# Wider row pitch for the a_hi/a_lo operand buffers, with the sq, zs and zw scratch buffers re-homed in SBUF

A Trainium2 kernel in raw Bass, reviewed for correctness before it was run.

## The reference

~~~python
import jax, jax.numpy as jnp
from jax import lax
import numpy as np
D_MODEL = 2048
BATCH = 1
SEQ = 256
DEPTH = 2
DEC_BATCH = 8
DEC_SEQ = 1
PAST_LEN = 2048
PAGE_SIZE = 128
RET_HEADS = 8
RET_HEAD_DIM = 128
RET_WIDTH = RET_HEADS * RET_HEAD_DIM
CONV_CH = D_MODEL - RET_WIDTH
MIX_WIDTH = RET_WIDTH + CONV_CH
CONV_K = 31
P_DIM = 256
RET_CHUNK = 128
ROPE_BASE = 10000.0
EPS = 1e-6
IN_COLS = 4 * RET_WIDTH + 3 * CONV_CH
SPLITS = (RET_WIDTH, 2 * RET_WIDTH, 3 * RET_WIDTH, 4 * RET_WIDTH,
          4 * RET_WIDTH + CONV_CH, 4 * RET_WIDTH + 2 * CONV_CH)
kernel_name = "hymba_retention_conformer_step"
def _rms_norm(x, g):
    xf = x.astype(jnp.float32)
    y = xf * lax.rsqrt(jnp.mean(xf * xf, axis=-1, keepdims=True) + EPS)
    return (y * g.astype(jnp.float32)).astype(x.dtype)
def _layer_norm(x, g, b):
    xf = x.astype(jnp.float32)
    mu = jnp.mean(xf, axis=-1, keepdims=True)
    var = jnp.mean(jnp.square(xf - mu), axis=-1, keepdims=True)
    y = (xf - mu) * lax.rsqrt(var + EPS)
    return (y * g.astype(jnp.float32) + b.astype(jnp.float32)).astype(x.dtype)
def _rope(x, pos):
    half = RET_HEAD_DIM // 2
    inv = ROPE_BASE ** (-jnp.arange(half, dtype=jnp.float32) / half)
    ang = pos.astype(jnp.float32)[:, None] * inv[None, :]
    cos = jnp.cos(ang)[None, :, None, :]
    sin = jnp.sin(ang)[None, :, None, :]
    xf = x.astype(jnp.float32)
    x1, x2 = xf[..., :half], xf[..., half:]
    return jnp.concatenate([x1 * cos - x2 * sin, x1 * sin + x2 * cos], axis=-1)
def _log_gamma():
    return jnp.log1p(-jnp.exp2(-5.0 - jnp.arange(RET_HEADS, dtype=jnp.float32)))
def _retention_chunk(q, k, v, S, log_g):
    L = q.shape[2]
    idx = jnp.arange(L, dtype=jnp.float32)
    rel = idx[:, None] - idx[None, :]
    decay = jnp.where(rel >= 0, jnp.exp(log_g[:, None, None] * jnp.maximum(rel, 0.0)), 0.0)
    scores = jnp.einsum('bhid,bhjd->bhij', q, k) * decay[None]
    o_intra = jnp.einsum('bhij,bhjv->bhiv', scores, v)
    cross_decay = jnp.exp(log_g[:, None] * (idx[None, :] + 1.0))
    o_cross = jnp.einsum('bhid,bhdv->bhiv', q, S) * cross_decay[None, :, :, None]
    k_decay = jnp.exp(log_g[:, None] * (L - 1.0 - idx[None, :]))
    S_new = (jnp.exp(log_g * L)[None, :, None, None] * S
             + jnp.einsum('bhjd,bhjv->bhdv', k * k_decay[None, :, :, None], v))
    return o_intra + o_cross, S_new
def _retention(q, k, v, S0):
    B, H, L, _ = q.shape
    chunk = RET_CHUNK if L % RET_CHUNK == 0 else L
    nc = L // chunk
    log_g = _log_gamma()
    def blocks(t):
        return t.reshape(B, H, nc, chunk, t.shape[-1]).transpose(2, 0, 1, 3, 4)
    def step(S, qkv):
        qc, kc, vc = qkv
        o, S = _retention_chunk(qc, kc, vc, S, log_g)
        return S, o
    S, o = lax.scan(step, S0, (blocks(q), blocks(k), blocks(v)))
    o = o.transpose(1, 2, 0, 3, 4).reshape(B, H, L, RET_HEAD_DIM)
    return o, S
def _mixer(h, S0, buf0, pos, w_in, w_out, g_ret, w_dw, b_dw, g_cn, b_cn, w_pw2, b_pw2):
    Bsz, L, _ = h.shape
    z = h @ w_in
    q, k, v, g_r, a, b, g_c = jnp.split(z, SPLITS, axis=-1)
    heads = lambda t: t.reshape(Bsz, L, RET_HEADS, RET_HEAD_DIM)
    q = _rope(heads(q), pos)
    k = _rope(heads(k), pos) * (RET_HEAD_DIM ** -0.5)
    vf = heads(v).astype(jnp.float32)
    tr = lambda t: t.transpose(0, 2, 1, 3)
    o, S = _retention(tr(q), tr(k), tr(vf), S0.astype(jnp.float32))
    o = tr(o)
    mu = jnp.mean(o, axis=-1, keepdims=True)
    var = jnp.mean(jnp.square(o - mu), axis=-1, keepdims=True)
    o = ((o - mu) * lax.rsqrt(var + EPS)).reshape(Bsz, L, RET_WIDTH) * g_ret.astype(jnp.float32)
    ret_out = o.astype(h.dtype) * jax.nn.silu(g_r)
    u = a * jax.nn.sigmoid(b)
    full = jnp.concatenate([buf0.astype(u.dtype), u], axis=1)
    c = lax.conv_general_dilated(full, w_dw[:, None, :].astype(u.dtype), (1,), 'VALID',
                                 dimension_numbers=('NWC', 'WIO', 'NWC'),
                                 feature_group_count=CONV_CH) + b_dw
    c = jax.nn.silu(_layer_norm(c, g_cn, b_cn))
    c = c @ w_pw2 + b_pw2
    conv_out = c * jax.nn.silu(g_c)
    m = jnp.concatenate([ret_out, conv_out], axis=-1) @ w_out
    return m, S.astype(h.dtype), full[:, -(CONV_K - 1):]
def _trunk(x, p, S_all, buf_all, pos, w_in, w_out, g_ret, w_dw, b_dw, g_cn, b_cn,
           w_pw2, b_pw2, g_pre, g_post, w_ple, g_ple, w_ple_gate):
    new_S, new_buf = [], []
    for i in range(DEPTH):
        hn = _rms_norm(x, g_pre[i])
        m, S, buf = _mixer(hn, S_all[i], buf_all[i], pos, w_in[i], w_out[i], g_ret[i],
                           w_dw[i], b_dw[i], g_cn[i], b_cn[i], w_pw2[i], b_pw2[i])
        h = x + _rms_norm(m, g_post[i])
        e = _rms_norm(p[i] @ w_ple[i], g_ple[i])
        x = h + jax.nn.sigmoid(h @ w_ple_gate[i]) * e
        new_S.append(S)
        new_buf.append(buf)
    return x, jnp.stack(new_S), jnp.stack(new_buf)
def setup_inputs(seed: int = 0) -> dict:
    key = jax.random.key(seed)
    ks = jax.random.split(key, 24)
    f32 = jnp.float32
    nrm = lambda k, shape, s: jax.random.normal(k, shape, f32) * s
    gain = lambda k, shape: 1.0 + 0.02 * jax.random.normal(k, shape, f32)
    return {
        "x_prompt": nrm(ks[0], (BATCH, SEQ, D_MODEL), 1.0),
        "x_sample": nrm(ks[1], (DEC_BATCH, DEC_SEQ, D_MODEL), 1.0),
        "state_ret": nrm(ks[2], (DEPTH, DEC_BATCH, RET_HEADS, RET_HEAD_DIM, RET_HEAD_DIM), 0.05),
        "state_conv": nrm(ks[3], (DEPTH, DEC_BATCH, CONV_K - 1, CONV_CH), 0.5),
        "p_prompt": nrm(ks[4], (DEPTH, BATCH, SEQ, P_DIM), 1.0),
        "p_sample": nrm(ks[5], (DEPTH, DEC_BATCH, DEC_SEQ, P_DIM), 1.0),
        "w_in": nrm(ks[6], (DEPTH, D_MODEL, IN_COLS), D_MODEL ** -0.5),
        "w_out": nrm(ks[7], (DEPTH, MIX_WIDTH, D_MODEL), MIX_WIDTH ** -0.5),
        "g_ret": gain(ks[8], (DEPTH, RET_WIDTH)),
        "w_dw": nrm(ks[9], (DEPTH, CONV_K, CONV_CH), CONV_K ** -0.5),
        "b_dw": nrm(ks[10], (DEPTH, CONV_CH), 0.01),
        "g_cn": gain(ks[11], (DEPTH, CONV_CH)),
        "b_cn": nrm(ks[12], (DEPTH, CONV_CH), 0.01),
        "w_pw2": nrm(ks[13], (DEPTH, CONV_CH, CONV_CH), CONV_CH ** -0.5),
        "b_pw2": nrm(ks[14], (DEPTH, CONV_CH), 0.01),
        "g_pre": gain(ks[15], (DEPTH, D_MODEL)),
        "g_post": gain(ks[16], (DEPTH, D_MODEL)),
        "w_ple": nrm(ks[17], (DEPTH, P_DIM, D_MODEL), P_DIM ** -0.5),
        "g_ple": gain(ks[18], (DEPTH, D_MODEL)),
        "w_ple_gate": nrm(ks[19], (DEPTH, D_MODEL, D_MODEL), D_MODEL ** -0.5),
    }
def reference(x_prompt, x_sample, state_ret, state_conv, p_prompt, p_sample, w_in, w_out,
              g_ret, w_dw, b_dw, g_cn, b_cn, w_pw2, b_pw2, g_pre, g_post, w_ple, g_ple,
              w_ple_gate):
    weights = (w_in, w_out, g_ret, w_dw, b_dw, g_cn, b_cn, w_pw2, b_pw2,
               g_pre, g_post, w_ple, g_ple, w_ple_gate)
    Bp, Lp, _ = x_prompt.shape
    S0_p = jnp.zeros((DEPTH, Bp, RET_HEADS, RET_HEAD_DIM, RET_HEAD_DIM), x_prompt.dtype)
    buf0_p = jnp.zeros((DEPTH, Bp, CONV_K - 1, CONV_CH), x_prompt.dtype)
    pos_p = jnp.arange(Lp, dtype=jnp.int32)
    y_prompt, state_ret_prompt, state_conv_prompt = _trunk(
        x_prompt, p_prompt, S0_p, buf0_p, pos_p, *weights)
    Ls = x_sample.shape[1]
    pos_s = PAST_LEN + jnp.arange(Ls, dtype=jnp.int32)
    y_sample, state_ret_sample, state_conv_sample = _trunk(
        x_sample, p_sample, state_ret, state_conv, pos_s, *weights)
    return (y_prompt, y_sample, state_ret_prompt, state_conv_prompt,
            state_ret_sample, state_conv_sample)
_drawn_inputs = setup_inputs
def setup_inputs(seed=0):
    import zlib
    import numpy as np
    out = dict(_drawn_inputs(seed))
    spreads = {}
    factors = {'g_ret': 52.244,
     'b_dw': 4.937,
     'g_cn': 75.985,
     'b_cn': 151.718,
     'b_pw2': 103.993,
     'g_post': 8.339,
     'g_ple': 13.16}
    for name, (base, spread) in spreads.items():
        noise = np.random.default_rng([zlib.crc32(name.encode()), seed]).standard_normal(out[name].shape)
        drawn = base * np.exp(spread * noise) if base else spread * noise
        out[name] = __import__('jax').numpy.asarray(drawn.astype(out[name].dtype))
    for name, factor in factors.items():
        out[name] = (out[name] * factor).astype(out[name].dtype)
    return out
~~~

## The kernel before

This version passed the check below.

Parts that the change does not touch are left out, as marked.

~~~python
import numpy as np
import concourse.bass as bass
from concourse import mybir
from contextlib import ExitStack
F32 = mybir.dt.float32
F32R = mybir.dt.float32r
ACT = mybir.ActivationFunctionType
ALU = mybir.AluOpType
AX = mybir.AxisListType
P = 128
DEPTH, D_MODEL, SEQ, DEC, PAST = 2, 2048, 256, 8, 2048
HEADS, CONV, TAPS, P_DIM = 8, 1024, 31, 256
EPS = 1e-6
R = SEQ + DEC
KT = D_MODEL // P
CT = CONV // P
PT = P_DIM // P
PAD = TAPS - 1
UW = PAD + R
SLAB = KT * P
RING, RAW = 4, 2
T_C, T_H, T_G, T_W, T_O, T_OP, T_T, TILES = 0, 16, 48, 56, 64, 76, 96, 112
S_C, S_H, S_G, S_W, S_O, S_OP, S_T, SLABS = 0, 16, 48, 56, 60, 72, 80, 96
V_PRE, V_POST, V_PLE, V_RET, V_BDW, V_GCN, V_BCN, V_BPW, V_DW = 0, 16, 32, 48, 56, 64, 72, 80, 88
VW = V_DW + CT * TAPS
K_ID, K_TRI, K_COS, K_SIN = 0, P, 2 * P, 2 * P + R
K_KDEC = K_SIN + R
K_GI = K_KDEC + 2 * HEADS
K_GAM = K_GI + 3 * HEADS
K_END = K_GAM + HEADS
K_MASK = K_END + HEADS
KW = K_MASK + DEC
CONV_0, CONV_H0, CONV_C, CONV_1, CONV_2, CONV_3 = 12, 25, 20, 22, 13, 27
TAPS_DONE = CT * TAPS + 3 + 3 * 2 + 2 * 2 + 3 + 2
def constants():
# ... lines 36 to 54 left out
    c[:, K_MASK:K_MASK + DEC] = (row[:, None] % DEC) == np.arange(DEC)[None, :]
    return c
def out_and_ple():
    for j in range(4):
# ... lines 59 to 61 left out
M_DONE, E_DONE = 28, 32
def tile_done_at(l, t):
    return t + (TILES * l + 1)
def bank_free_at(l, pair):
    return pair + (TILES // 2 * l + 1)
def read_out_at(l, pair):
    return pair + (TILES // 2 * l + 2)
class Signals:
    def __init__(self, nc):
        self.vecs_in = nc.alloc_semaphore("vecs_in")
        self.consts_in = nc.alloc_semaphore("consts_in")
        self.x_in = [nc.alloc_semaphore(f"x_in_{g}") for g in range(4)]
        self.p_in = nc.alloc_semaphore("p_in")
        self.convstate_in = nc.alloc_semaphore("convstate_in")
        self.state_in = nc.alloc_semaphore("state_in")
        self.state_out = nc.alloc_semaphore("state_out")
        self.sprompt_out = nc.alloc_semaphore("sprompt_out")
        self.scp_out = nc.alloc_semaphore("scp_out")
        self.scs_out = nc.alloc_semaphore("scs_out")
        self.y_out = nc.alloc_semaphore("y_out")
        self.hi_ready = nc.alloc_semaphore("hi_ready")
        self.lo_ready = nc.alloc_semaphore("lo_ready")
        self.tile_done = nc.alloc_semaphore("tile_done")
        self.xhi_ready = nc.alloc_semaphore("xhi_ready")
        self.xin_ready = nc.alloc_semaphore("xin_ready")
        self.chi_ready = nc.alloc_semaphore("chi_ready")
        self.c_ready = nc.alloc_semaphore("c_ready")
        self.phi_ready = nc.alloc_semaphore("phi_ready")
        self.pin_ready = nc.alloc_semaphore("pin_ready")
        self.rhi_ready = nc.alloc_semaphore("rhi_ready")
        self.ret_ready = nc.alloc_semaphore("ret_ready")
        self.cohi_ready = nc.alloc_semaphore("cohi_ready")
        self.cout_ready = nc.alloc_semaphore("cout_ready")
        self.hhi_ready = nc.alloc_semaphore("hhi_ready")
        self.h_ready = nc.alloc_semaphore("h_ready")
        self.sq_ready = nc.alloc_semaphore("sq_ready")
        self.sq_used = nc.alloc_semaphore("sq_used")
        self.sum_done = nc.alloc_semaphore("sum_done")
        self.stat_scaled = nc.alloc_semaphore("stat_scaled")
        self.stat_rs = nc.alloc_semaphore("stat_rs")
        self.diag_ready = nc.alloc_semaphore("diag_ready")
        self.bcast_done = nc.alloc_semaphore("bcast_done")
        self.bcast_read = nc.alloc_semaphore("bcast_read")
        self.small_set = nc.alloc_semaphore("small_set")
        self.consts_set = nc.alloc_semaphore("consts_set")
        self.pad_set = nc.alloc_semaphore("pad_set")
        self.rfac_step = nc.alloc_semaphore("rfac_step")
        self.tanh_ready = nc.alloc_semaphore("tanh_ready")
        self.u_ready = nc.alloc_semaphore("u_ready")
        self.ust_ready = nc.alloc_semaphore("ust_ready")
        self.tap_done = nc.alloc_semaphore("tap_done")
        self.sconv_step = nc.alloc_semaphore("sconv_step")
        self.gc_ready = nc.alloc_semaphore("gc_ready")
        self.ln_summed = nc.alloc_semaphore("ln_summed")
        self.mean_done = nc.alloc_semaphore("mean_done")
        self.ln_centered = nc.alloc_semaphore("ln_centered")
        self.ln_squared = nc.alloc_semaphore("ln_squared")
        self.ln_scaled = nc.alloc_semaphore("ln_scaled")
        self.silu_ready = nc.alloc_semaphore("silu_ready")
        self.rope_step = nc.alloc_semaphore("rope_step")
        self.rope_done = nc.alloc_semaphore("rope_done")
        self.kv_ready = nc.alloc_semaphore("kv_ready")
        self.stack_hi_ready = nc.alloc_semaphore("stack_hi_ready")
        self.stack_in = nc.alloc_semaphore("stack_in")
        self.scores_done = nc.alloc_semaphore("scores_done")
        self.rows_ready = nc.alloc_semaphore("rows_ready")
        self.p_ready = nc.alloc_semaphore("p_ready")
        self.vbd_ready = nc.alloc_semaphore("vbd_ready")
        self.values_done = nc.alloc_semaphore("values_done")
        self.snew_ready = nc.alloc_semaphore("snew_ready")
        self.sprompt_ready = nc.alloc_semaphore("sprompt_ready")
        self.bn_done = nc.alloc_semaphore("bn_done")
        self.stat_ready = nc.alloc_semaphore("stat_ready")
        self.pool_step = nc.alloc_semaphore("pool_step")
        self.ret_rs = nc.alloc_semaphore("ret_rs")
        self.sample_out_done = nc.alloc_semaphore("sample_out_done")
        self.os_ready = nc.alloc_semaphore("os_ready")
        self.sample_rows_done = nc.alloc_semaphore("sample_rows_done")
        self.og_ready = nc.alloc_semaphore("og_ready")
        self.turn_done = nc.alloc_semaphore("turn_done")
        self.rt_ready = nc.alloc_semaphore("rt_ready")
        self.sg_ready = nc.alloc_semaphore("sg_ready")
        self.h_step = nc.alloc_semaphore("h_step")
        self.e_step = nc.alloc_semaphore("e_step")
        self.gate_step = nc.alloc_semaphore("gate_step")
        self.xnew = nc.alloc_semaphore("xnew")
def build(nc, ctx, x_t, p_t, s_ret, s_conv, vecs_d, consts_d, w_in, w_pw, w_out, w_ple, w_gate,
          y_t, sp_out, scp_out, ss_out, scs_out):
    sb_at = {}
    cursor = [(nc.sbuf_base + 31) // 32 * 32]
    def sb(name, shape, dt=F32, at=None):
        size = int(np.prod(shape[1:])) * 4
        where = cursor[0] if at is None else at
        if at is None:
            cursor[0] = (cursor[0] + size + 31) // 32 * 32
        assert where + size <= nc.sbuf_usable_end, (name, where, size)
        sb_at[name] = (where, where + size)
        return nc.alloc_sbuf_tensor_at(name, shape, dt, offset=where)
    raw = sb("raw", [P, RAW, SLAB])
    whi = sb("whi", [P, RING, SLAB], F32R)
    wlo = sb("wlo", [P, RING, SLAB], F32R)
    a_hi = sb("a_hi", [P, KT, R], F32R)
    a_lo = sb("a_lo", [P, KT, R], F32R)
    b_hi = sb("b_hi", [P, KT, R], F32R)
    b_lo = sb("b_lo", [P, KT, R], F32R)
    c_buf = sb("c_buf", [P, CT, R], at=sb_at["b_hi"][0] + CT * R * 4)
    gc_buf = sb("gc_buf", [P, CT, R], at=sb_at["b_lo"][0] + CT * R * 4)
    c_lo = sb("c_lo", [P, CT, R], F32R, at=sb_at["c_buf"][0])
    x = sb("x", [P, KT, R])
    vecs = sb("vecs", [P, DEPTH, VW])
    cst = sb("cst", [P, KW])
    ones = sb("ones", [P, P])
    ones_mean = sb("ones_mean", [P, P])
    r_x = sb("r_x", [P, R])
    r_t = sb("r_t", [P, R])
    diag = sb("diag", [P, R])
    acc = [sb(f"acc{i}", [P, R]) for i in range(2)]
    sq = sb("sq", [P, 2, R])
    tmp = [sb(f"tmp{i}", [P, R]) for i in range(4)]
    small = sb("small", [P, 192])
    work = cursor[0]
    m_buf = sb("m_buf", [P, KT, R], at=work)
    e_buf = sb("e_buf", [P, KT, R], at=sb_at["m_buf"][1])
    u_buf = sb("u_buf", [P, CT, UW], at=work)
    ln_sq = sb("ln_sq", [P, CT, R], at=work)
    c_hi = sb("c_hi", [P, CT, R], F32R, at=work)
    ust = sb("ust", [P, CT, TAPS, DEC], at=sb_at["u_buf"][1])
    s_new = sb("s_new", [P, DEC * P], at=sb_at["u_buf"][1])
    heads_at = sb_at["ust"][1]
    sprod = sb("sprod", [P, CT // 2, DEC, TAPS], at=heads_at)
    cursor[0] = heads_at
    vbd = sb("vbd", [32, DEC, P], F32R)
    zs = sb("zs", [P, 2, R])
    zw = sb("zw", [P, 2, R])
    qk = sb("qk", [P, 2, R])
    vt = sb("vt", [P, R])
    vrow = sb("vrow", [P, 2 * P])
    krow = sb("krow", [P, 2 * P])
    pmat = sb("pmat", [P, 3 * P])
    stack_cols = sb("stack_cols", [P, 2, 4, DEC], F32R)
    stack = sb("stack", [32, P], F32R)
    og = sb("og", [P, 3, P])
    s_prompt = sb("s_prompt", [P, P])
    gz = sb("gz", [P, R])
    sg = sb("sg", [P, R])
    rt = sb("rt", [P, R])
    qks = sb("qks", [P, 2, DEC])
    vs = sb("vs", [P, DEC])
    os_t = sb("os_t", [P, DEC])
    heads_end = cursor[0]
    cursor[0] = max(heads_end, sb_at["e_buf"][1])
    p_in = sb("p_in", [P, PT, R])
    assert sb_at["sprod"][1] <= sb_at["vbd"][1]
    def sm(name, at, n):
        return small[:, at:at + n]
    st, rs = sm("st", 0, 3), sm("rs", 4, 3)
    rx3, r2 = sm("rx3", 8, 3), sm("r2", 12, 2)
# ... lines 219 to 229 left out
    ps = [nc.alloc_psum_tensor(f"ps{i}", [P, 512], F32) for i in range(8)]
# ... lines 231 to 236 left out
    raw_in = [nc.alloc_semaphore("raw_even_in"), nc.alloc_semaphore("raw_odd_in")]
    acc_free = [nc.alloc_semaphore("acc_even_free"), nc.alloc_semaphore("acc_odd_free")]
    ST_X, ST_LN, ST_M, ST_E = range(4)
    def stat_at(l, k):
        return 4 * l + k + 1
    def spread_at(l, k):
        return 3 * l + {ST_X: 1, ST_M: 2, ST_E: 3}[k]
    def squares_at(l):
        return 4 + 3 * KT * l
    def vec(l, at, n=1):
        return vecs[:, l, bass.ds(at, n)]
    def wide(ap, shape):
        return ap.unsqueeze(1).to_broadcast(shape)
    def rows(t, tile, n=1):
        return t[:, :, :].rearrange("p k r -> p (k r)")[:, bass.ds(tile * R, n * R)]
    block = ctx.enter_context(nc.Block())
    @block.sync
    def _(sp):
        def load(l, slab, j, src, first_row, cols=SLAB, first=False):
            if not first:
                sp.wait_ge(s.lo_ready, slab + (SLABS * l - 1))
            sp.dma_start(raw[:, j % RAW, 0:cols], src[bass.ds(first_row, P), :]).then_inc(raw_in[j % RAW], 16)
        def load_x(g):
            sp.dma_start(x[:, 4 * g:4 * g + 4, :], x_t[:, 4 * g:4 * g + 4, :]).then_inc(s.x_in[g], 16)
        for l in range(DEPTH):
# ... lines 262 to 280 left out
            for j in range(4):
                load(l, S_OP + 2 * j, 2 * j, w_out, P * (16 * l + 12 + j))
                load(l, S_OP + 2 * j + 1, 2 * j + 1, w_ple, P * (4 * l + j), 4 * PT * P)
            with sp.Fori(0, 4) as i:
                for j in range(4):
# ... lines 286 to 295 left out
    def _(pe):
# ... lines 297 to 302 left out
                    k_wait(k)
                if k in among:
                    among[k]()
                w = at + P * k
                hi, lo = operands(k)
                pe.matmul(accum[bank][:, 0:R], whi[:, slot, w:w + P], hi, start=k == 0, stop=False)
                pe.matmul(accum[bank][:, 0:R], whi[:, slot, w:w + P], lo, start=False, stop=False)
                mm = pe.matmul(accum[bank][:, 0:R], wlo[:, slot, w:w + P], hi, start=False, stop=k == k_tiles - 1)
            mm.then_inc(s.tile_done, 1)
        in_a = lambda k: (a_hi[:, k, :], a_lo[:, k, :])
        in_b = lambda k: (b_hi[:, k, :], b_lo[:, k, :])
        in_c = lambda k: (c_hi[:, k, :], c_lo[:, k, :])
        mixed = lambda k: in_b(k) if k < HEADS else in_a(k - HEADS)
        in_p = lambda k: in_a(CT + k)
        def stat_sum(l, k, *bufs):
            for c, (r0, r1) in enumerate(((0, P), (P, 2 * P), (2 * P, R))):
                for buf in bufs:
                    mm = pe.matmul(ps_p[0:r1 - r0, c:c + 1], buf[:, r0:r1], ones[:, 0:1], start=buf is bufs[0],
                                   stop=buf is bufs[-1])
# ... lines 322 to 365 left out
        def ret_turn(l, h):
# ... lines 367 to 369 left out
            pe.transpose(ps_s0[:, 2 * P:R], og[0:DEC, 2, :], cst[0:DEC, K_ID:K_ID + DEC]).then_inc(s.turn_done, 1)
        def three_tiles(l, tile, slab, operands, k_wait, behind):
            for g, t in ((0, 0), (0, 1), (1, 0), (1, 1), (0, 2), (1, 2), (2, 0), (2, 1), (2, 2), (3, 0), (3, 1),
                         (3, 2)):
                if g == 0:
                    pe.wait_ge(acc_free[t % 2], bank_free_at(l, tile // 2))
                    pe.wait_ge(s.lo_ready, slab + (SLABS * l + t + 1))
                for k in range(4 * g, 4 * g + 4):
# ... lines 378 to 388 left out
        def head(l, h, prev, turn):
            for j in range(4):
                among = {}
                if turn and j == 0:
                    among = {15: lambda: ret_turn(l, h - 2)}
                if prev and j == 3:
                    among = {6: lambda: ret_sample_rows(l, h - 1)}
# ... lines 396 to 404 left out
        for l in range(DEPTH):
            if l == 0:
                pe.wait_ge(s.consts_set, 1)
            for j in range(4):
                gemm(l, j // 2, j % 2, S_C + j, j, 0, KT, in_a,
                     k_wait=(lambda k: pe.wait_ge(s.xin_ready, KT * l + k + 1)) if j == 0 else None,
                     among={4: sum_x, 14: lambda: stat_bcast(l,
                             ST_X)} if j == 1 and l else {13: sum_x} if j == 1 else {})
# ... lines 413 to 441 left out
            for j in range(4):
                for e in range(2):
                    gemm(l, (T_W + 2 * j) // 2, e % 2, S_W + j, j, e * CT * P, CT, in_c, fresh=e == 0,
                         k_wait=(lambda k: pe.wait_ge(s.c_ready,
                                                      3 * l + (1, 1, 2, 2, 3, 3, 3,
                                                              3)[k])) if j == 0 and e == 0 else None)
            pe.wait_ge(s.ln_scaled, 2 * l + 2)
            for j in range(4):
                gemm(l, T_O // 2 + j // 2, j % 2, S_O + j, j, 0, KT, mixed,
                     k_wait=(lambda k: pe.wait_ge(s.ret_ready, HEADS * l + k + 2) if k < HEADS
                             else pe.wait_ge(s.cout_ready, CT * l + k - HEADS + 1)) if j == 0 else None)
            with pe.Fori(1, 3) as i:
# ... lines 454 to 465 left out
            def sum_e():
                pe.wait_ge(s.sq_used, squares_at(l) + E_DONE)
                pe.wait_ge(s.bcast_read, spread_at(l, ST_M))
                stat_sum(l, ST_E, acc[3 * l % 2])
            three_tiles(l, T_T, S_T, in_b, lambda k: pe.wait_ge(s.h_ready, 4 * l + k // 4 + 1),
                        {0: sum_e, 3: lambda: stat_bcast(l, ST_E)})
            gemm(l, T_T // 2 + 1, 1, S_T + 3, 3, 0, KT, in_b)
# ... lines 473 to 477 left out
    def _(act):
        def next_hi(l, body, slot, tile, cols=SLAB):
            act.wait_ge(raw_in[slot % RAW], body * 32 + 16 * (SLABS // 2 * l + 3 + slot // 2))
            act.wait_ge(s.tile_done, tile_done_at(l, tile))
            nc.scalar.activation(whi[:, slot, 0:cols], raw[:, slot % RAW, 0:cols], ACT.Copy).then_inc(s.hi_ready, 1)
        def square(n, side, src):
            act.wait_ge(s.sq_used, n - 1)
            nc.scalar.activation(sq[:, side, :], src, ACT.Square).then_inc(s.sq_ready, 1)
        def conv_in(l, i):
            for j in range(4):
# ... lines 488 to 492 left out
                else:
# ... lines 494 to 496 left out
                    nc.scalar.activation(ust_flat[:, bass.ds(ct * (TAPS * DEC) + PAD * DEC, DEC)],
                                         u_flat[:, bass.ds(ct * UW + PAD + SEQ,
                                                           DEC)], ACT.Copy).then_inc(s.ust_ready, 1)
        def ret_rows(l, h):
            kcol = lambda chunk: small[:, bass.ds((h - 1) * 2 + (16 + chunk), 1)]
# ... lines 502 to 504 left out
            nc.scalar.activation(krow[:, P:2 * P], ps_tr[:, 3 * P:4 * P], ACT.Copy, scale=kcol(1))
            nc.scalar.activation(stack[:, :], ps_st[0:32, 0:P], ACT.Copy).then_inc(s.rows_ready, 1)
            for b in range(DEC):
                block_of_b = nc.scalar.activation(vbd[:, b, :], ps_st[0:32, P:2 * P], ACT.Copy,
                                                  scale=cst[0:32, K_MASK + b:K_MASK + b + 1])
            block_of_b.then_inc(s.vbd_ready, 1)
        def ret_prompt_state(l, h):
            n = h + HEADS * l
            act.wait_ge(s.values_done, n)
            act.wait_ge(s.sprompt_out, 16 * n - 15)
            nc.scalar.activation(s_prompt[:, :], ps_tr[:, 0:P], ACT.Copy,
                                 scale=cst[:, bass.ds((h - 1) + K_END, 1)]).then_inc(s.sprompt_ready, 1)
            act.wait_ge(s.sprompt_ready, n)
            act.dma_start(sp_out[bass.ds(n * P - P, P), :], s_prompt[:, :]).then_inc(s.sprompt_out, 16)
        def gate_silu(l, h):
            n = h + HEADS * l
            act.wait_ge(acc_free[1], read_out_at(l, 2 * h + (T_H // 2 - 1)))
            act.wait_ge(s.rt_ready, n)
            nc.scalar.activation(sg[:, :], gz[:, :], ACT.Silu).then_inc(s.sg_ready, 1)
        def head(l, h, prev, turn):
            n = h + HEADS * l
# ... lines 526 to 528 left out
            if prev or l:
                act.wait_ge(s.rope_done, n)
            nc.scalar.activation(zs[:, 0, :], accum[0][:, 0:R], ACT.Copy)
            nc.scalar.activation(zw[0:64, 0, :], accum[0][64:P, 0:R], ACT.Copy)
            nc.scalar.activation(zw[64:P, 0, :], accum[0][0:64, 0:R], ACT.Copy).then_inc(acc_free[0], 1)
            if prev:
                ret_rows(l, h)
            next_hi(l, 4 + h, 0, 4 * h + T_H)
            act.wait_ge(s.tile_done, tile_done_at(l, 4 * h + (T_H + 1)))
            nc.scalar.activation(zs[:, 1, :], accum[1][:, 0:R], ACT.Copy)
            nc.scalar.activation(zw[0:64, 1, :], accum[1][64:P, 0:R], ACT.Copy)
            nc.scalar.activation(zw[64:P, 1, :], accum[1][0:64, 0:R], ACT.Copy).then_inc(acc_free[1], 1)
            if prev:
                ret_prompt_state(l, h)
# ... lines 543 to 547 left out
            act.wait_ge(s.tile_done, tile_done_at(l, 4 * h + (T_H + 2)))
            nc.scalar.activation(vt[:, :], accum[0][:, 0:R], ACT.Copy).then_inc(acc_free[0], 1)
            if prev:
                ret_samples_out(l, h)
            act.wait_ge(s.kv_ready, n + 1)
            nc.scalar.activation(stack_cols[:, 0, 0:2, :], wide(qks[:, 1, :], [P, 2, DEC]), ACT.Copy)
            nc.scalar.activation(stack_cols[:, 1, 0:4:2, :], wide(vs[:, :], [P, 2, DEC]),
                                 ACT.Copy).then_inc(s.stack_hi_ready, 1)
            next_hi(l, 4 + h, 2, 4 * h + (T_H + 2))
            next_hi(l, 4 + h, 3, 4 * h + (T_H + 3))
            if prev:
                state_in(l, h)
        def state_in(l, h):
            n = h + HEADS * l
            act.wait_ge(s.sample_out_done, n)
            act.wait_ge(s.state_out, 16 * n)
            act.dma_start(s_new[:, :], s_ret[bass.ds(n * P, P), :]).then_inc(s.state_in, 16)
        def ret_samples_out(l, h):
            n = h + HEADS * l
            act.wait_ge(s.sample_out_done, n)
            nc.scalar.activation(os_t[:, :], ps_st[:, 2 * P:2 * P + DEC], ACT.Copy).then_inc(s.os_ready, 1)
            act.dma_start(ss_out[bass.ds(n * P - P, P), :], s_new[:, :]).then_inc(s.state_out, 16)
        def ret_normalise(l, h):
            act.wait_ge(s.ret_rs, h + HEADS * l)
# ... lines 572 to 576 left out
        def ret_round(l, h):
            act.wait_ge(s.rt_ready, h + (HEADS * l + 1))
            nc.scalar.activation(rows(b_hi, h - 1), rt[:, :], ACT.Copy).then_inc(s.rhi_ready, 1)
        def channel_silu(l, c):
            act.wait_ge(s.ln_scaled, 2 * l + 1 + c // 4)
            nc.scalar.activation(c_buf[:, c, :], c_buf[:, c, :], ACT.Silu, bias=vec(l, V_BCN + c),
                                 scale=vec(l, V_GCN + c)).then_inc(s.silu_ready, 1)
        u_flat = u_buf[:, :, :].rearrange("p c r -> p (c r)")
        act.dma_start(vecs[:, :, :], vecs_d).then_inc(s.vecs_in, 16)
        act.dma_start(cst[:, :], consts_d).then_inc(s.consts_in, 16)
        def first_hi(j):
            act.wait_ge(raw_in[j % RAW], 16 * (j // RAW + 1))
            nc.scalar.activation(whi[:, j, :], raw[:, j % RAW, :], ACT.Copy).then_inc(s.hi_ready, 1)
        act.wait_ge(s.vecs_in, 16)
        for g in range(4):
            act.wait_ge(s.x_in[g], 16)
            for k in range(4 * g, 4 * g + 4):
                nc.scalar.activation(a_hi[:, k, :], x[:, k, :], ACT.Copy,
                                     scale=vec(0, V_PRE + k)).then_inc(s.xhi_ready, 1)
            if g == 0:
                first_hi(0)
        first_hi(1)
        for g in range(4):
            nc.scalar.activation(e_buf[:, 4 * g:4 * g + 4, :], x[:, 4 * g:4 * g + 4, :],
                                 ACT.Square).then_inc(s.sq_ready, 1)
        first_hi(2)
        first_hi(3)
        for l in range(DEPTH):
# ... lines 605 to 618 left out
            if l:
                act.wait_ge(s.pin_ready, l)
            act.dma_start(p_in[:, :, :], p_t[l, :, :, :]).then_inc(s.p_in, 16)
            head(l, 0, False, False)
            act.wait_ge(s.scs_out, 16 * (l + 1))
# ... lines 624 to 628 left out
            for t in range(CT):
# ... lines 630 to 635 left out
                act.wait_ge(acc_free[t % 2], read_out_at(l, (T_G + t) // 2))
                nc.scalar.activation(gc_buf[:, t, :], tmp[t % 2][:, :], ACT.Silu).then_inc(s.gc_ready, 1)
                if t == 0:
                    ret_rows(l, 8)
# ... lines 640 to 648 left out
                    ret_round(l, 8)
                next_hi(l, 12 + t // 4, t % 4, T_G + t)
                for part, c0, c1 in {4: ((0, 0, 2), (1, 2, 4)), 5: ((2, 4, 8),)}.get(t, ()):
                    for c in range(c0, c1):
                        channel_silu(l, c)
                    act.wait_ge(s.silu_ready, CT * l + c1)
                    nc.scalar.activation(c_hi[:, c0:c1, :], c_buf[:, c0:c1, :], ACT.Copy).then_inc(s.chi_ready, 1)
            act.wait_ge(s.tile_done, tile_done_at(l, T_W - 1))
            act.wait_ge(s.p_in, 16 * (l + 1))
            nc.scalar.activation(a_hi[:, CT:CT + PT, :], p_in[:, :, :], ACT.Copy).then_inc(s.phi_ready, 1)
            for j in range(4):
                for e in range(2):
                    act.wait_ge(acc_free[e], read_out_at(l, T_W // 2 + j))
                    nc.scalar.activation(a_hi[:, 2 * j + e, :], gc_buf[:, 2 * j + e, :],
                                         ACT.Copy).then_inc(s.cohi_ready, 1)
                next_hi(l, 14, j, T_W + 2 * j + 1)
            act.wait_ge(s.state_out, 16 * HEADS * (l + 1))
            act.wait_ge(s.sprompt_out, 16 * HEADS * (l + 1) + 1)
            def tile_out(n, side, dst, gain):
                act.wait_ge(s.tile_done, tile_done_at(l, n + T_O))
                square(n + squares_at(l), side, accum[side][:, 0:R])
                nc.scalar.activation(dst, accum[side][:, 0:R], ACT.Copy, scale=vec(l, gain)).then_inc(acc_free[side], 1)
            def out_body(i, cols=(SLAB,) * 4):
                for j in range(4):
                    tile_out(4 * i + j, j % 2, rows(m_buf, 4 * i + j), 4 * i + (V_POST + j))
                    next_hi(l, 15 + i, j, 4 * i + (T_O + j), cols[j])
            out_cols = (SLAB, 4 * PT * P, SLAB, 4 * PT * P)
            with act.Fori(0, 2) as i:
                out_body(i)
            out_body(2, out_cols)
            for n, (kind, tile, slab, e) in enumerate(out_and_ple(), T_OP - T_O):
                if kind == "m":
                    tile_out(n, n % 2, m_buf[:, tile, :], V_POST + tile)
                else:
                    tile_out(n, n % 2, e_buf[:, tile, :], V_PLE + tile)
                if kind == "e" and e == 3:
                    for j in (slab - 1, slab) if slab < 7 else (slab - 1,):
                        next_hi(l, 18 + j // 4, j % 4, T_O + n, out_cols[j] if j < 4 else SLAB)
            for g in range(4):
                act.wait_ge(s.h_step, 8 * l + (2, 4, 6, 8)[g])
                nc.scalar.activation(b_hi[:, 4 * g:4 * g + 4, :], x[:, 4 * g:4 * g + 4, :],
                                     ACT.Copy).then_inc(s.hhi_ready, 1)
                if g == 1:
                    next_hi(l, 19, 3, T_T - 1)
            def gate_tanh(i, j, bank):
                t = 4 * i + j
                act.wait_ge(s.tile_done, tile_done_at(l, t + T_T))
                if not isinstance(i, int) or t >= 2:
                    act.wait_ge(s.xnew, t + (KT * l - 1))
                nc.scalar.activation(tmp[j % 2][:, :], bank[:, 0:R], ACT.Tanh, scale=0.5).then_inc(acc_free[j % 2], 1)
            def next_x(t, side):
                act.wait_ge(s.xnew, t + (KT * l + 1))
                act.wait_ge(s.sq_used, t + (squares_at(l) + 2 * KT - 1))
                nc.scalar.activation(rows(a_hi, t), rows(x, t), ACT.Copy,
                                     scale=vec(l + 1, t + V_PRE)).then_inc(s.xhi_ready, 1)
                nc.scalar.activation(sq[:, side, :], rows(x, t), ACT.Square).then_inc(s.sq_ready, 1)
            for j in range(4):
                gate_tanh(0, j, first_banks[j])
                if j >= 2 and not last:
                    next_x(j - 2, j % 2)
                next_hi(l, 20, j, j + T_T)
            with act.Fori(1, 3) as i:
                for j in range(4):
# ... lines 712 to 727 left out
    def _(dve):
        v = nc.vector
        dw = lambda l, at: vecs[:, l, bass.ds(at + V_DW, 1)]
        def lo(l, body, slot, cols=SLAB):
            dve.wait_ge(s.hi_ready, body * 4 + (SLABS * l + slot + 1))
            v.tensor_tensor(wlo[:, slot, 0:cols], raw[:, slot % RAW, 0:cols], whi[:, slot, 0:cols].bitcast(F32),
                            ALU.subtract).then_inc(s.lo_ready, 1)
        def x_lo(l, t):
            dve.wait_ge(s.xhi_ready, t + (KT * l + 1))
            v.scalar_tensor_tensor(rows(a_lo, t), rows(x, t), vec(l, t + V_PRE), rows(a_hi, t).bitcast(F32),
                                   ALU.mult, ALU.subtract).then_inc(s.xin_ready, 1)
        def stat_scale(l, k, width):
            dve.wait_ge(s.sum_done, stat_at(l, k))
            v.tensor_scalar(st[:, 0:2], ps_p[:, 0:2], 1.0 / width, EPS, ALU.mult, ALU.add)
            v.tensor_scalar(st[0:DEC, 2:3], ps_p[0:DEC, 2:3], 1.0 / width, EPS, ALU.mult,
                            ALU.add).then_inc(s.stat_scaled, 1)
        def stat_diag(l, k):
            dve.wait_ge(s.stat_rs, stat_at(l, k))
            v.tensor_scalar(diag[:, 0:P], ident, rs[:, 0:1], None, ALU.mult)
# ... lines 747 to 775 left out
        def conv_u(l, ct):
            dve.wait_ge(s.tanh_ready, ct + (CT * l + 1))
            dve.wait_ge(acc_free[1], read_out_at(l, ct))
            v.scalar_tensor_tensor(u_flat[:, bass.ds(ct * UW + PAD, R)], tmp[2][:, :], 1.0, tmp[1][:, :], ALU.add,
                                   ALU.mult).then_inc(s.u_ready, 1)
        def taps(l, done, ct, k0, k1, first, last):
            done = done + TAPS_DONE * l
            even = c_flat[:, bass.ds(ct * R, SEQ)]
            odd = tmp[3][:, 0:SEQ]
            for m in range(first, last):
                src = u_flat[:, bass.ds(ct * UW + (k0 + m), SEQ)]
                w = dw(l, ct * TAPS + (k0 + m))
                if m == 0 and k0 == 0:
                    dve.wait_ge(s.u_ready, ct + (CT * l + 1))
                    v.tensor_scalar(even, src, w, vec(l, ct + V_BDW), ALU.mult, ALU.add).then_inc(s.tap_done, 1)
                elif m == 0:
                    dve.wait_ge(s.tap_done, done)
# ... lines 793 to 861 left out
        def head(l, h, prev, turn, beside):
# ... lines 863 to 877 left out
            dve.wait_ge(s.rope_step, 2 * n + 2)
            v.tensor_tensor(qk[:, :, :], zs[:, :, :], zw[:, :, :], ALU.add).then_inc(s.rope_done, 1)
            beside[1]()
            if turn:
# ... lines 882 to 900 left out
            dve.wait_ge(s.sg_ready, n + 1)
            v.tensor_tensor(gz[:, :], accum[1][:, 0:R], r_x[:, :], ALU.mult).then_inc(acc_free[1], 1)
            lo(l, body, 3)
        def parts(l, segments):
# ... lines 905 to 939 left out
        for l in range(DEPTH):
# ... lines 941 to 972 left out
            conv_0 = parts(l, [segment(0, CONV_0, CONV_H0)])
            samples = (lambda: sample_products(l, 0), lambda: sample_sums(l, 0),
                       lambda: sample_products(l, 1), lambda: sample_sums(l, 1))
            head(l, 0, False, False, [lambda j=j: (samples[j](), conv_0[j]()) for j in range(4)])
            head(l, 1, True, False, parts(l, [segment(0, CONV_H0, TAPS), segment(1, CONV_C, TAPS),
                                              segment(2, CONV_C, TAPS)]))
# ... lines 979 to 1041 left out
            for j in range(4):
                for e in range(2):
                    c = 2 * j + e
                    dve.wait_ge(s.tile_done, tile_done_at(l, T_W + c))
                    v.scalar_tensor_tensor(gc_buf[:, c, :], accum[e][:, 0:R], vec(l, V_BPW + c), gc_buf[:, c, :],
                                           ALU.add, ALU.mult).then_inc(acc_free[e], 1)
                    if e == 0 and j:
                        lo(l, 15, j - 1)
                if j == 0:
                    lo(l, 14, 3)
                    dve.wait_ge(s.phi_ready, l + 1)
                    v.tensor_tensor(a_lo[:, CT:CT + PT, :], p_in[:, :, :], a_hi[:, CT:CT + PT, :].bitcast(F32),
                                    ALU.subtract).then_inc(s.pin_ready, 1)
                for e in range(2):
                    c = 2 * j + e
                    dve.wait_ge(s.cohi_ready, CT * l + c + 1)
                    v.tensor_tensor(a_lo[:, c, :], gc_buf[:, c, :], a_hi[:, c, :].bitcast(F32),
                                    ALU.subtract).then_inc(s.cout_ready, 1)
            lo(l, 15, 3)
            with dve.Fori(0, 2) as i:
                for j in range(4):
                    lo(l, 16 + i, j)
            for body in (18, 19):
                for j in range(4):
                    lo(l, body, j, (SLAB, 4 * PT * P)[j % 2])
            lo(l, 20, 0)
            lo(l, 20, 1)
# ... lines 1069 to 1072 left out
            dve.wait_ge(acc_free[1], read_out_at(l, (T_O + M_DONE) // 2 - 1))
            group = lambda t, g: t[:, 4 * g:4 * g + 4, :]
            def scale_m(g):
                v.tensor_tensor(group(m_buf, g), group(m_buf, g), wide(r_t[:, :], [P, 4, R]),
# ... lines 1077 to 1098 left out
            def gate_mul(t, pair, side):
                dve.wait_ge(acc_free[side], read_out_at(l, pair + T_T // 2))
                v.scalar_tensor_tensor(tmp[2 + side][:, :], tmp[side][:, :], 1.0, rows(e_buf, t), ALU.add,
                                       ALU.mult).then_inc(s.gate_step, 1)
            def gate_add(t, side):
                dve.wait_ge(s.gate_step, t + (KT * l + 1))
                v.tensor_tensor(rows(x, t), rows(x, t), tmp[2 + side][:, :], ALU.add).then_inc(s.xnew, 1)
            def gate_tiles(i, last_body=False):
                e = rows(e_buf, 4 * i, 4).rearrange("p (k r) -> p k r", k=4)
                v.tensor_tensor(e, e, wide(r_t[:, :], [P, 4, R]), ALU.mult).then_inc(s.e_step, 1)
                dve.wait_ge(s.e_step, i + (4 * l + 1))
# ... lines 1110 to 1129 left out
    def _(pool):
        def add_square(n, buf, first):
            pool.wait_ge(s.sq_ready, n + 1)
            pool.wait_ge(s.sq_used, n)
            if first:
                nc.gpsimd.tensor_copy(buf[:, :], sq[:, n % 2, :]).then_inc(s.sq_used, 1)
            else:
                nc.gpsimd.tensor_tensor(buf[:, :], buf[:, :], sq[:, n % 2, :], ALU.add).then_inc(s.sq_used, 1)
        def root(l, k):
            pool.wait_ge(s.stat_scaled, stat_at(l, k))
# ... lines 1140 to 1176 left out
def kernel(x_prompt, x_sample, state_ret, state_conv, p_prompt, p_sample, w_in, w_out, g_ret, w_dw,
# ... lines 1178 to 1221 left out
    args = [nc.dram_tensor(k, w.shape, F32, kind="ExternalInput").ap() for k, w in ins.items()]
    args += [nc.dram_tensor(k, shape, F32, kind="ExternalOutput").ap() for k, shape in outs.items()]
# ... lines 1224 to 1233 left out
~~~

## The change

The change spaces the 264-column tiles of `a_hi` and `a_lo` at a pitch of 320 elements. Every access goes through `0:R` or the new `operand` helper, so only the 264 live columns are touched. To pay for the 7168 extra bytes per partition, `zs` and `zw` move into `gc_buf`, which is idle while the heads run. `sq` moves onto `gz` and `sg`, which are idle while squares are being formed.

~~~diff
--- before.py
+++ after.py
@@ -17,8 +17,9 @@
 PT = P_DIM // P
 PAD = TAPS - 1
 UW = PAD + R
 SLAB = KT * P
+PITCH = 320
 RING, RAW = 4, 2
 T_C, T_H, T_G, T_W, T_O, T_OP, T_T, TILES = 0, 16, 48, 56, 64, 76, 96, 112
 S_C, S_H, S_G, S_W, S_O, S_OP, S_T, SLABS = 0, 16, 48, 56, 60, 72, 80, 96
 V_PRE, V_POST, V_PLE, V_RET, V_BDW, V_GCN, V_BCN, V_BPW, V_DW = 0, 16, 32, 48, 56, 64, 72, 80, 88
@@ -159,10 +160,10 @@
         return nc.alloc_sbuf_tensor_at(name, shape, dt, offset=where)
     raw = sb("raw", [P, RAW, SLAB])
     whi = sb("whi", [P, RING, SLAB], F32R)
     wlo = sb("wlo", [P, RING, SLAB], F32R)
-    a_hi = sb("a_hi", [P, KT, R], F32R)
-    a_lo = sb("a_lo", [P, KT, R], F32R)
+    a_hi = sb("a_hi", [P, KT, PITCH], F32R)
+    a_lo = sb("a_lo", [P, KT, PITCH], F32R)
     b_hi = sb("b_hi", [P, KT, R], F32R)
     b_lo = sb("b_lo", [P, KT, R], F32R)
     c_buf = sb("c_buf", [P, CT, R], at=sb_at["b_hi"][0] + CT * R * 4)
     gc_buf = sb("gc_buf", [P, CT, R], at=sb_at["b_lo"][0] + CT * R * 4)
@@ -175,9 +176,8 @@
     r_x = sb("r_x", [P, R])
     r_t = sb("r_t", [P, R])
     diag = sb("diag", [P, R])
     acc = [sb(f"acc{i}", [P, R]) for i in range(2)]
-    sq = sb("sq", [P, 2, R])
     tmp = [sb(f"tmp{i}", [P, R]) for i in range(4)]
     small = sb("small", [P, 192])
     work = cursor[0]
     m_buf = sb("m_buf", [P, KT, R], at=work)
@@ -190,10 +190,10 @@
     heads_at = sb_at["ust"][1]
     sprod = sb("sprod", [P, CT // 2, DEC, TAPS], at=heads_at)
     cursor[0] = heads_at
     vbd = sb("vbd", [32, DEC, P], F32R)
-    zs = sb("zs", [P, 2, R])
-    zw = sb("zw", [P, 2, R])
+    zs = sb("zs", [P, 2, R], at=sb_at["gc_buf"][0])
+    zw = sb("zw", [P, 2, R], at=sb_at["zs"][1])
     qk = sb("qk", [P, 2, R])
     vt = sb("vt", [P, R])
     vrow = sb("vrow", [P, 2 * P])
     krow = sb("krow", [P, 2 * P])
@@ -203,8 +203,9 @@
     og = sb("og", [P, 3, P])
     s_prompt = sb("s_prompt", [P, P])
     gz = sb("gz", [P, R])
     sg = sb("sg", [P, R])
+    sq = sb("sq", [P, 2, R], at=sb_at["gz"][0])
     rt = sb("rt", [P, R])
     qks = sb("qks", [P, 2, DEC])
     vs = sb("vs", [P, DEC])
     os_t = sb("os_t", [P, DEC])
@@ -248,8 +249,10 @@
     def wide(ap, shape):
         return ap.unsqueeze(1).to_broadcast(shape)
     def rows(t, tile, n=1):
         return t[:, :, :].rearrange("p k r -> p (k r)")[:, bass.ds(tile * R, n * R)]
+    def operand(t, tile):
+        return t[:, :, :].rearrange("p k r -> p (k r)")[:, bass.ds(tile * PITCH, R)]
     block = ctx.enter_context(nc.Block())
     @block.sync
     def _(sp):
         def load(l, slab, j, src, first_row, cols=SLAB, first=False):
@@ -308,9 +311,9 @@
                 pe.matmul(accum[bank][:, 0:R], whi[:, slot, w:w + P], hi, start=k == 0, stop=False)
                 pe.matmul(accum[bank][:, 0:R], whi[:, slot, w:w + P], lo, start=False, stop=False)
                 mm = pe.matmul(accum[bank][:, 0:R], wlo[:, slot, w:w + P], hi, start=False, stop=k == k_tiles - 1)
             mm.then_inc(s.tile_done, 1)
-        in_a = lambda k: (a_hi[:, k, :], a_lo[:, k, :])
+        in_a = lambda k: (a_hi[:, k, 0:R], a_lo[:, k, 0:R])
         in_b = lambda k: (b_hi[:, k, :], b_lo[:, k, :])
         in_c = lambda k: (c_hi[:, k, :], c_lo[:, k, :])
         mixed = lambda k: in_b(k) if k < HEADS else in_a(k - HEADS)
         in_p = lambda k: in_a(CT + k)
@@ -590,9 +593,9 @@
         act.wait_ge(s.vecs_in, 16)
         for g in range(4):
             act.wait_ge(s.x_in[g], 16)
             for k in range(4 * g, 4 * g + 4):
-                nc.scalar.activation(a_hi[:, k, :], x[:, k, :], ACT.Copy,
+                nc.scalar.activation(a_hi[:, k, 0:R], x[:, k, :], ACT.Copy,
                                      scale=vec(0, V_PRE + k)).then_inc(s.xhi_ready, 1)
             if g == 0:
                 first_hi(0)
         first_hi(1)
@@ -654,13 +657,13 @@
                     act.wait_ge(s.silu_ready, CT * l + c1)
                     nc.scalar.activation(c_hi[:, c0:c1, :], c_buf[:, c0:c1, :], ACT.Copy).then_inc(s.chi_ready, 1)
             act.wait_ge(s.tile_done, tile_done_at(l, T_W - 1))
             act.wait_ge(s.p_in, 16 * (l + 1))
-            nc.scalar.activation(a_hi[:, CT:CT + PT, :], p_in[:, :, :], ACT.Copy).then_inc(s.phi_ready, 1)
+            nc.scalar.activation(a_hi[:, CT:CT + PT, 0:R], p_in[:, :, :], ACT.Copy).then_inc(s.phi_ready, 1)
             for j in range(4):
                 for e in range(2):
                     act.wait_ge(acc_free[e], read_out_at(l, T_W // 2 + j))
-                    nc.scalar.activation(a_hi[:, 2 * j + e, :], gc_buf[:, 2 * j + e, :],
+                    nc.scalar.activation(a_hi[:, 2 * j + e, 0:R], gc_buf[:, 2 * j + e, :],
                                          ACT.Copy).then_inc(s.cohi_ready, 1)
                 next_hi(l, 14, j, T_W + 2 * j + 1)
             act.wait_ge(s.state_out, 16 * HEADS * (l + 1))
             act.wait_ge(s.sprompt_out, 16 * HEADS * (l + 1) + 1)
@@ -698,9 +701,9 @@
                 nc.scalar.activation(tmp[j % 2][:, :], bank[:, 0:R], ACT.Tanh, scale=0.5).then_inc(acc_free[j % 2], 1)
             def next_x(t, side):
                 act.wait_ge(s.xnew, t + (KT * l + 1))
                 act.wait_ge(s.sq_used, t + (squares_at(l) + 2 * KT - 1))
-                nc.scalar.activation(rows(a_hi, t), rows(x, t), ACT.Copy,
+                nc.scalar.activation(operand(a_hi, t), rows(x, t), ACT.Copy,
                                      scale=vec(l + 1, t + V_PRE)).then_inc(s.xhi_ready, 1)
                 nc.scalar.activation(sq[:, side, :], rows(x, t), ACT.Square).then_inc(s.sq_ready, 1)
             for j in range(4):
                 gate_tanh(0, j, first_banks[j])
@@ -733,9 +736,9 @@
             v.tensor_tensor(wlo[:, slot, 0:cols], raw[:, slot % RAW, 0:cols], whi[:, slot, 0:cols].bitcast(F32),
                             ALU.subtract).then_inc(s.lo_ready, 1)
         def x_lo(l, t):
             dve.wait_ge(s.xhi_ready, t + (KT * l + 1))
-            v.scalar_tensor_tensor(rows(a_lo, t), rows(x, t), vec(l, t + V_PRE), rows(a_hi, t).bitcast(F32),
+            v.scalar_tensor_tensor(operand(a_lo, t), rows(x, t), vec(l, t + V_PRE), operand(a_hi, t).bitcast(F32),
                                    ALU.mult, ALU.subtract).then_inc(s.xin_ready, 1)
         def stat_scale(l, k, width):
             dve.wait_ge(s.sum_done, stat_at(l, k))
             v.tensor_scalar(st[:, 0:2], ps_p[:, 0:2], 1.0 / width, EPS, ALU.mult, ALU.add)
@@ -1049,14 +1052,14 @@
                         lo(l, 15, j - 1)
                 if j == 0:
                     lo(l, 14, 3)
                     dve.wait_ge(s.phi_ready, l + 1)
-                    v.tensor_tensor(a_lo[:, CT:CT + PT, :], p_in[:, :, :], a_hi[:, CT:CT + PT, :].bitcast(F32),
+                    v.tensor_tensor(a_lo[:, CT:CT + PT, 0:R], p_in[:, :, :], a_hi[:, CT:CT + PT, 0:R].bitcast(F32),
                                     ALU.subtract).then_inc(s.pin_ready, 1)
                 for e in range(2):
                     c = 2 * j + e
                     dve.wait_ge(s.cohi_ready, CT * l + c + 1)
-                    v.tensor_tensor(a_lo[:, c, :], gc_buf[:, c, :], a_hi[:, c, :].bitcast(F32),
+                    v.tensor_tensor(a_lo[:, c, 0:R], gc_buf[:, c, :], a_hi[:, c, 0:R].bitcast(F32),
                                     ALU.subtract).then_inc(s.cout_ready, 1)
             lo(l, 15, 3)
             with dve.Fori(0, 2) as i:
                 for j in range(4):
~~~

## The check

The check is the build for the chip, then a run in the instruction-level simulator with its race detector on. The run must end, and the outputs must be finite and agree with the reference within bounds. The ways it can end:

A. it passes
B. a data race: two accesses to the same memory (SBUF, PSUM or DRAM) that nothing orders, a PSUM bank conflict among them
C. a semaphore race: a wait that different increments can meet, or an increment or clear that is not ordered with a wait and can change what the wait sees
D. deadlock or hang: instructions wait on each other for ever, whether the build finds the cycle, the simulator stops, or the run times out
E. NaN or inf turns up in an output or on the way
F. wrong values: finite, but they differ from the reference by more than the check allows
G. a read of memory that was never written or still holds another tile's data, or an access out of bounds
H. the build refuses the kernel: no space, an operand or instruction that the hardware rules do not allow, or a check of the builder such as low-precision accumulation
I. the chip stops the program with an error

## The review, before the run

**Space.** The two padded buffers add 2 × 16 × 56 × 4 = 7168 bytes. Removing `sq`, `zs` and `zw` from the cursor returns 6336. The total goes from 226528 to 227360 bytes above the base, which fits 224 KiB if the base and any reserve are small. `sprod` (3968 bytes) still fits under `vbd` (4096).

**Pitch.** The visible readers and writers of `a_hi`/`a_lo` are converted: `in_a`, the first x rounding, `p_in`, the conv output, `next_x` and `x_lo`. `operand` steps by `PITCH` and takes `R` columns. Pad columns 264..319 are never read. Safe.

**zs/zw on gc_buf.** They take `gc_buf` tiles 0..3, which are `b_lo` tiles 8..11.
- The heads write `b_hi`/`b_lo` rows 0..7 only.
- The first `gc_buf` write waits on `acc_free[t % 2]` for a T_G tile. DVE raises that after the last head's `qk = zs + zw`, which itself waited for `rope_step`.
- In layer 1, ACT writes `zs` only after T_H tiles, long after the layer 0 gate matmuls read `b_lo`.

Safe.

**sq on gz/sg, in time.** The last `sg` read precedes `rt_ready`, which precedes `ret_round`, so T_O squares come later. Layer 1's `gz` needs `r_x`, which needs the squares summed. Safe against `gz`/`sg` themselves.

**sq against e_buf.** This place deserves the least trust. Offsets from `work`:
- `m_buf` is 0..16896 and `e_buf` is 16896..33792.
- `heads_at` is 9408 + 7936 = 17344.
- With `zs`/`zw` gone, the cursor runs: `vbd` to 21440, `qk` 23552, `vt` 24608, `vrow`/`krow` 26656, `pmat` 28192, `stack_cols` 28448, `stack` 28960, `og` 30496, `s_prompt` 31008.
- So `gz` is 31008..32064 and `sg` is 32064..33120, and `sq` covers 31008..33120.

That lies wholly inside `e_buf`. Before the change `gz` began 4224 bytes higher, at 35232, past the end of `e_buf`, and `sq` was outside the work area altogether. Since (31008 − 16896) = 13 × 1056 + 384, `sq[:, 0]` is `e_buf` tile 13 from column 96 plus tile 14 columns 0..95. `sq[:, 1]` is tile 14 from column 96 plus tile 15 columns 0..95.

Both buffers are live together in `tile_out`: it squares the bank into `sq[:, side]`, then copies the bank into `e_buf`. With M_DONE = 28 and E_DONE = 32, e tiles 12..15 are n = 28..31.
- At n = 28, ACT writes `sq[:, 0]` and Pool starts `add_square` on it.
- At n = 29, ACT's `act.wait_ge(s.sq_used, n - 1)` proves only that square 27 is consumed.
- ACT then copies into `e_buf` tile 13, whose columns 96..263 are `sq[:, 0]`, while Pool may still be reading square 28.

The other visible waits on this path are `tile_done` and, for weight slabs, `raw_in`. PE's e sum, which waits for `E_DONE`, comes only at T_T. Nothing shown orders the copy after Pool's read. The Trainium skill's page "Trainium Architecture — The Big Picture" says engines synchronise only through semaphores.

The next tile repeats it: the copy to tile 14 overlaps `sq[:, 0]` of n = 30 and `sq[:, 1]` of n = 29.

The values are damaged as well. The n = 30 square overwrites tile 13 from column 96, and the n = 31 square overwrites tile 14 from column 96. Layer 0's `next_x` then writes squares over e tiles 13..15 before `gate_mul` reads them. With the detector on, the ACT/Pool conflict in layer 0 should be reported before any output comparison.

**Semaphores.** No increment or wait count changes, so no new deadlock or semaphore race appears. Squares are finite, so NaN is unlikely.

Chances: A 4%, B 80%, C 1%, D 1%, E 1%, F 8%, G 1%, H 4%, I 0%.

Forecast: B

## The result

The version failed with a data race.

~~~text
RaceCondition: Single-core race (core 0)
WRITE(e_buf_75) without proper synchronization with prior op READ(sq_96) which is Pool instruction #84, but this WRITE is only synchronized with Pool instructions through #83.
Prior Instruction I-13279 :  PL TensorTensor wait:S[sq_used]>=32 out=[dt.float32@acc0_67_set:[[264, 128], [1, 264]]] in=[dt.float32@acc0_67_set:[[264, 128], [1, 264]], dt.float32@sq_96_set:[[528, 128], [1, 264]]] op=AluOpType.add  update:S[sq_used]++1
Current Instruction I-7504 : ACT Activation out=[dt.float32@e_buf_75_set+3432:[[4224, 128], [1, 264]]] in=[dt.float32@ps1_set:[[512, 128], [1, 264]], 0, dt.float32@vecs_60_set+45:[[672, 128], [1, 1]], 0] func=ActivationFunctionType.Copy  update:S[acc_odd_free]++1
~~~

## The repair

A later version passed the same check. Against the failing version:

~~~diff
--- before.py
+++ after.py
@@ -198,26 +198,26 @@
     vrow = sb("vrow", [P, 2 * P])
     krow = sb("krow", [P, 2 * P])
     pmat = sb("pmat", [P, 3 * P])
     stack_cols = sb("stack_cols", [P, 2, 4, DEC], F32R)
     stack = sb("stack", [32, P], F32R)
     og = sb("og", [P, 3, P])
     s_prompt = sb("s_prompt", [P, P])
     gz = sb("gz", [P, R])
     sg = sb("sg", [P, R])
-    sq = sb("sq", [P, 2, R], at=sb_at["gz"][0])
     rt = sb("rt", [P, R])
     qks = sb("qks", [P, 2, DEC])
     vs = sb("vs", [P, DEC])
     os_t = sb("os_t", [P, DEC])
     heads_end = cursor[0]
     cursor[0] = max(heads_end, sb_at["e_buf"][1])
     p_in = sb("p_in", [P, PT, R])
+    sq = sb("sq", [P, 2, R], at=sb_at["p_in"][0])
     assert sb_at["sprod"][1] <= sb_at["vbd"][1]
     def sm(name, at, n):
         return small[:, at:at + n]
     st, rs = sm("st", 0, 3), sm("rs", 4, 3)
     rx3, r2 = sm("rx3", 8, 3), sm("r2", 12, 2)
     kk = small[:, 16:32].rearrange("p (h c) -> p h c", c=2)
     gi = small[:, 32:56].rearrange("p (h c) -> p h c", c=3)
     g2 = small[:, 56:80].rearrange("p (h c) -> p h c", c=3)
     rs8 = small[:, 80:96].rearrange("p (a b) -> p a b", a=2)
~~~

## Which parts matter

Each of these was run through the same check:

- only the part of the repair at lines 215 to 215 (from `assert sb_at["sprod"][1] <= sb_at["vbd"][1]`) of the failing version: passed the check

## Why

**The fault.** The change moves `sq` with `sq = sb("sq", [P, 2, R], at=sb_at["gz"][0])`. It also takes `zs` and `zw` off the cursor, which lowers `gz` by 4224 bytes relative to `work`. `gz` now lies inside `e_buf`, so `sq` does too.

In bytes from `work`:
- `m_buf` ends at 2 × 8448 = 16896, and `e_buf` runs to 33792.
- `heads_at` is 9408 + 7936 = 17344. Summing `vbd` through `s_prompt` puts `gz` at 31008 and the end of `sg` at 33120.
- `e_buf` tile 13 starts at 16896 + 13 × 1056 = 30624, so `sq[:, 0]` begins at its column 96.
- `sq[:, 0]` therefore covers tile 13 columns 96–263 and tile 14 columns 0–95. `sq[:, 1]` covers the rest of tile 14 and tile 15 columns 0–95.

With `zs` and `zw` still on the cursor, `gz` would start at 35232, beyond `e_buf`. `gz` and `sg` may share with `e_buf` because head work and output tiles are separated in time. `sq` may not, because `tile_out` fills both for the same tile.

**The message.** The ACT write goes to `e_buf` at +3432 = 13 × 264, tile 13. Its gain is `vecs` +45 = `V_PLE` + 13, so this is layer 0. `enumerate` starts at `T_OP - T_O` = 12 and `E_DONE` is 32, so e tiles 12–15 are n = 28–31 and tile 13 is n = 29.

The Pool read waits `S[sq_used]>=32`. `add_square` waits for its own index and `squares_at(0)` is 4, so it consumes the square of n = 28, held in `sq[:, 0]`. At n = 29 ACT calls `square(33, ...)`, whose `act.wait_ge(s.sq_used, n - 1)` proves only that squares up to index 31 are consumed. That is the "through #83" of the message; #84 is index 32. The copy into tile 13 follows with no further wait.

That wait was correct for a two-slot `sq` standing alone. It guards slot reuse, not a write through another name.

**The repair.** The line that matters is `sq = sb("sq", [P, 2, R], at=sb_at["p_in"][0])`. The part run shows that adding it alone passes, with the old line still present: the later assignment rebinds `sq`, and the first allocation is unused. Deleting the old line is tidying.

`p_in` starts at or after `sb_at["e_buf"][1]`, and its 2 × 264 × 4 = 2112 bytes are exactly the size of `sq`. The overlap with `e_buf` is gone, so this is a cure.

The new sharing is also ordered:
- ACT's own read of `p_in` raises `phi_ready`, for which DVE waits before its j = 1 `acc_free` increments.
- DVE's read comes before its j = 1 `acc_free` increments, for which ACT waits before the squares.
- Layer 1's reload of `p_in` against Pool's last reads of `sq` depends partly on lines left out; the passing run covers it.

The pitch of 320 and the move of `zs` and `zw` onto `gc_buf` stay in the passing version, so the check finds no fault in them.

An added wait on Pool before the copy would only silence this report (not run). The square of n = 30 would still overwrite tile 13 from column 96, after ACT has stored that tile.

**Not settled.** The run stopped at the race, so no run shows the wrong values.

## On a chip

Yes, by the code and the layout arithmetic: ACT stores e tile 13 at n = 29 and then, later in its own stream, writes the square of n = 30 over its columns 96–263, so `gate_mul` would read values made from squares, scaled by `r_t` or not, in place of e whatever the timing. The reported race could also spoil the sum of squares if the copy reached `sq[:, 0]` before Pool read it, since the Trainium skill's page "Trainium Architecture — The Big Picture" says engines run in parallel and synchronise only through semaphores; whether it would on a given run is a matter of timing that nothing shown settles. No chip run is shown.

## The review in hindsight

The review was right, in letter and in place. The deciding step was not to stop at the sharing the change declares. It first cleared `sq` against `gz` and `sg` in time, then laid out the work area in bytes and found that removing `zs` and `zw` had pulled `gz` under `e_buf`: "That lies wholly inside `e_buf`."

It then read the wait by its exact meaning: "`act.wait_ge(s.sq_used, n - 1)` proves only that square 27 is consumed." The message repeats this, with the ACT write to tile 13 against Pool's read of square 28.

It also saw that the values are damaged apart from the race and that the detector would speak first. Its clearing of `zs` and `zw` on `gc_buf`, and of the pitch, is borne out by the repaired version, which keeps both and passes. No real flaw stands out.

## What to carry to other kernels

When a buffer is placed at the address of another, list every region that covers those bytes, and compute the offsets again if the same change adds or removes anything ahead of it on the cursor. Clearing the pair named in the `at=` expression is not enough when the host itself lies in a shared area. A wait that guards slot reuse in a two-slot buffer can leave both slots unread once the new one is written, so it does not protect those bytes from a write through another name.
